# A change to a kernel

A Trainium2 kernel in Tile for eight cores. Each change is traced through the code before it is run; then its result is given, and at the end why.

## The inputs

From the reference program:

~~~python
D_MODEL = 1024
BATCH = 1
SEQ = 256
DEPTH = 1
MEM_LEN = 256
D_RNN = D_MODEL
LRU_HEADS = 16
LRU_HEAD_DIM = D_RNN // LRU_HEADS
LRU_CONV = 4
LRU_C = 8.0
D_CONV = D_MODEL
CONF_KERNEL = 31
N_BRANCH = 2
D_IN = 2 * D_RNN + 2 * D_CONV + N_BRANCH * D_MODEL
XA_HEADS = 4
XA_HEAD_DIM = D_MODEL // XA_HEADS
N_EXPERTS = 32
TOP_K = 4
D_EXPERT = D_MODEL
SWIGLU_ALPHA = 1.702
SWIGLU_LIMIT = 7.0
MOE_BLOCK = 256
NORM_EPS = 1e-5
kernel_name = "hybrid_rglru_conformer_xattn_moe_encoder"
~~~

The reference program's inputs, by name, type and shape, before any split over the cores:

~~~text
x: bfloat16 [1, 256, 1024]
mem: bfloat16 [1, 256, 1024]
norm_mix_g: bfloat16 [1, 1024]
w_in: bfloat16 [1, 1024, 6144]
b_branch_gate: bfloat16 [1, 2, 1024]
lru_conv_w: bfloat16 [1, 4, 1024]
lru_conv_b: bfloat16 [1, 1024]
lru_w_a: bfloat16 [1, 2, 16, 64, 64]
lru_b_a: bfloat16 [1, 2, 1024]
lru_w_i: bfloat16 [1, 2, 16, 64, 64]
lru_b_i: bfloat16 [1, 2, 1024]
lru_lambda: bfloat16 [1, 2, 1024]
w_rnn_out: bfloat16 [1, 1024, 1024]
conf_dw_w: bfloat16 [1, 31, 1024]
conf_dw_b: bfloat16 [1, 1024]
conf_ln_g: bfloat16 [1, 1024]
conf_ln_b: bfloat16 [1, 1024]
w_conf_out: bfloat16 [1, 1024, 1024]
w_out: bfloat16 [1, 1024, 1024]
norm_xa_g: bfloat16 [1, 1024]
norm_mem_g: bfloat16 [1, 1024]
xa_w_q: bfloat16 [1, 1024, 1024]
xa_w_kv: bfloat16 [1, 1024, 2048]
xa_w_o: bfloat16 [1, 1024, 1024]
norm_ffn_g: bfloat16 [1, 1024]
router_w: bfloat16 [1, 1024, 32]
router_b: bfloat16 [1, 32]
exp_w_up: bfloat16 [1, 32, 1024, 2048]
exp_b_up: bfloat16 [1, 32, 2048]
exp_w_down: bfloat16 [1, 32, 1024, 1024]
exp_b_down: bfloat16 [1, 32, 1024]
final_norm_g: bfloat16 [1024]
~~~

## The kernel

This version passes the check below. Parts that the changes do not touch are left out, as marked.

~~~python
import concourse.bass as bass
from concourse import mybir
BF = mybir.dt.bfloat16
F32 = mybir.dt.float32
I32 = mybir.dt.int32
AF = mybir.ActivationFunctionType
ALU = mybir.AluOpType
AX = mybir.AxisListType
ALL = ("core_a", "core_b", "hbm")
RG = [list(range(8))]
EPS = 1e-5
DEBUG = ""
NRING = 6
SLOT = 4096
NTMP = 12
CAP = 64
DEPTH = 4
def input_shard_spec():
    col = (None, None, ALL)
    return {
        "b_branch_gate": col,
        "lru_conv_w": col,
        "lru_conv_b": (None, ALL),
        "lru_w_a": (None, None, ALL, None, None),
        "lru_b_a": col,
# ... lines 26 to 46 left out
def kernel(tc, ins, outs):
    nc = tc.nc
    V, S, G, T = nc.vector, nc.scalar, nc.gpsimd, nc.tensor
    out = outs[0]
    def dep(a, b):
        tc.add_manual_dep(
            a.ins, b.ins.name,
            mybir.DependencyInfo(mybir.DependencyClass.Sync, mybir.DependencyReason.DATA),
            reason="bounded load queue")
    with tc.sbuf_pool(name="cst", bufs=1) as cp, tc.sbuf_pool(name="tmp", bufs=NTMP) as tp, tc.sbuf_pool(name="big", bufs=1) as bp:
        names = [0]
        def sb(shape, dt=F32, pool=cp):
            names[0] += 1
            return pool.tile(shape, dt, name=f"t{names[0]}")
        def tmp(shape, dt=F32):
            return tp.tile(shape, dt, name="tmp")
        def at(off, shape, dt=BF):
            names[0] += 1
            return bp.tile(shape, dt, name=f"b{names[0]}", offset=int(off))
        M1 = [i * SLOT for i in range(9)]
        M2 = [(9 + i) * SLOT for i in range(7)]
        M3 = [(16 + i) * SLOT for i in range(4)]
        RS = [(20 + i) * SLOT for i in range(NRING)]
        st_sb, stg = sb([128, 4]), sb([128, 8, 4])
        yr, yrg = sb([128, 512], BF), at(M3[0], [128, 8, 512])
        sl, slg = [sb([128, 256], BF) for _ in range(2)], [at(M3[2 + a], [128, 8, 256]) for a in range(2)]
        x2p, x2g = [sb([128, 97]) for _ in range(2)], [sb([128, 8, 97]) for _ in range(2)]
        part, rec = sb([128, 2, 1024], BF), sb([128, 8, 2, 128], BF)
        x3p, x3g = sb([128, 130]), sb([128, 8, 130])
        mgo, x1p, oo = ([sb([128, w], d) for _ in range(2)] for w, d in ((256, BF), (129, F32), (256, BF)))
        ident = sb([128, 128], BF)
        G.memset(ident[:], 0.0)
        G.affine_select(out=ident[:], in_=ident[:], compare_op=ALU.not_equal, fill=1.0, base=0,
                        pattern=[[-1, 128]], channel_multiplier=1)
        mhalf = sb([128, 4])
        V.memset(mhalf[:], -0.5)
        pid = nc.sync.partition_id()
        xt = at(M1[3], [128, 2, 1024])
        nc.sync.dma_start(out=xt[:], in_=ins["x"][0].rearrange("(a p) f -> p a f", p=128))
        R1, R2 = sb([64, 128], BF), sb([32, 128], BF)
        V.memset(R1[32:64, :], 0.0)
        V.memset(R2[:], 0.0)
        row = {}
        n = 0
        for nm, ap, cnt, eng in (
            ("dw", ins["conf_dw_w"][0], 31, 1),
            ("gmix", ins["norm_mix_g"][0].rearrange("(k p) -> k p", p=128), 8, 1),
            ("cw", ins["lru_conv_w"][0], 4, 1), ("cb", ins["lru_conv_b"][:, :], 1, 1),
            ("ba", ins["lru_b_a"][0], 2, 0), ("bi", ins["lru_b_i"][0], 2, 0), ("lam", ins["lru_lambda"][0], 2, 0),
            ("db", ins["conf_dw_b"][:, :], 1, 0), ("lg", ins["conf_ln_g"][:, :], 1, 0),
            ("lb", ins["conf_ln_b"][:, :], 1, 0), ("bg", ins["b_branch_gate"][0], 2, 0),
            ("gxa", ins["norm_xa_g"][:, :], 1, 0), ("gff", ins["norm_ffn_g"][:, :], 1, 0),
            ("gmem", ins["norm_mem_g"][0].rearrange("(k p) -> k p", p=128), 8, 0),
        ):
            if nm == "ba":
                n = 64
            row[nm] = (n, cnt, ap)
            if eng:
                S.dma_start(out=R1[n:n + cnt, :], in_=ap)
            n += cnt
        S.activation(sb([128, 1])[:], mhalf[:, 0:1], AF.Tanh)
        def small(*nms):
            for nm in nms:
                n, c, ap = row[nm]
                nc.sync.dma_start(out=R2[n - 64:n - 64 + c, :], in_=ap)
        wbd = at(M1[6] + 8960, [128, 4, 128])
        G.memset(wbd[:], 0.0)
        def gatew(gi, nm):
            for h in range(2):
                nc.sync.dma_start(
                    out=wbd[h * 64:(h + 1) * 64, gi:gi + 2, h * 64:(h + 1) * 64],
                    in_=ins[nm][0, :, h].rearrange("z i j -> i z j"))
        wi = at(M1[0], [128, 6, 8, 128])
        wv_in = ins["w_in"][0].rearrange("(k p) (s f) -> p s k f", p=128, s=6)
        def load_wi(s):
            nc.sync.dma_start(out=wi[:, s], in_=wv_in[:, s, :, bass.ds(pid * 128, 128)])
        load_wi(3)
        load_wi(2)
        gatew(0, "lru_w_a")
        load_wi(0)
        gatew(2, "lru_w_i")
        small("ba", "bi")
        load_wi(1)
        small("lam", "db", "lg")
        load_wi(4)
        small("lb", "bg")
        load_wi(5)
        small("gmem", "gxa", "gff")
        pidv = nc.vector.partition_id()
        memt = at(M2[0], [128, 2, 1024])
        nc.sync.dma_start(out=memt[:], in_=ins["mem"][0].rearrange("(a p) f -> p a f", p=128))
        def colw(nm, off):
            t = at(off, [128, 8, 128])
            nc.sync.dma_start(out=t[:], in_=ins[nm][0].rearrange("(k p) f -> p k f", p=128))
            return t
        rw, rbr, fgr, bup, bdn = sb([128, 32], BF), sb([1, 32], BF), sb([1, 128], BF), sb([64, 128], BF), sb([4, 1024], BF)
# ... lines 143 to 146 left out
        nc.sync.dma_start(out=wk[:], in_=kvv[:, :, bass.ds((pid // 2) * 256, 256)])
        nc.sync.dma_start(out=rbr[:], in_=ins["router_b"][:, :])
        nc.sync.dma_start(out=wv[:], in_=kvv[:, :, bass.ds(pid * 128 + 1024, 128)])
        nc.sync.dma_start(out=fgr[:], in_=ins["final_norm_g"][:].rearrange("(o f) -> o f", o=1))
        wcf = colw("w_conf_out", M2[3] + 2048)
        nc.sync.dma_start(out=bup[:], in_=ins["exp_b_up"][0].rearrange("e (f p) -> (e f) p", p=128))
        wout = colw("w_out", M2[4])
        nc.sync.dma_start(out=bdn[:], in_=ins["exp_b_down"][0])
        nc.sync.dma_start(out=wq[:], in_=ins["xa_w_q"][0].rearrange("(k p) f -> p k f", p=128))
        wo = colw("xa_w_o", M2[4] + 2048)
        prev = []
        order = RS + [M2[0], M2[1], M2[2], M1[5], M1[8]] + M3 + [M2[3], M1[0], M1[1], M2[5], M2[6], M1[2], M1[3], M1[4], M2[4], M1[6], M1[7]]
        cnt = [0]
        def wtile():
            cnt[0] += 1
            return at(order[(cnt[0] - 1) % len(order)], [128, 2, 1024])
        def stream(t, src):
            for h in range(2):
                d = nc.sync.dma_start(out=t[:, h], in_=src[h])
                if len(prev) >= DEPTH:
                    dep(d, prev[-DEPTH])
                prev.append(d)
# ... lines 169 to 180 left out
        def stream_to(n_):
            while done[0] < min(n_, len(srcs)):
                t = wtile()
                kind, e, src = srcs[done[0]]
                stream(t, src)
                bank[kind][e].append(t)
                done[0] += 1
        def used():
            freed[0] += 1
            stream_to(freed[0] + len(order))
# ... lines 191 to 195 left out
        G.affine_select(out=tri[:], in_=tri[:], compare_op=ALU.is_ge, fill=0.0, base=0,
                        pattern=[[1, 128]], channel_multiplier=-1)
# ... lines 198 to 211 left out
        sem = list(cc.sems)
        def split(dst, src):
            S.copy(dst[:, 0], src)
            V.tensor_tensor(dst[:, 1], src, dst[:, 0], op=ALU.subtract)
        def gather(dst, src):
            s = sem.pop()
            nd = len(dst.shape)
            inc = cc.remote_dma_broadcast_einops(dst[:], src[:], remote_sem=s, repeat="R p f -> S p R f")
            cc.wait_inc(s, inc, acquire=[dst[:]])
        def pow_m05(dst, src, n_):
            G.tensor_tensor(dst, src, mhalf[:, 0:n_], op=ALU.pow)
        def rstd_of(ss, n_=2):
            t = sb([128, n_])
            r = sb([128, n_])
            V.tensor_scalar(t[:], ss, 1.0 / 1024, EPS, op0=ALU.mult, op1=ALU.add)
            pow_m05(r[:], t[:], n_)
            return r
# ... lines 229 to 231 left out
        def ps(shape, dt=F32):
            return pp.tile(shape, dt, name="ps")
        def mm(o, l, r, i, n_):
            T.matmul(o, l, r, start=(i == 0), stop=(i == n_ - 1))
        wrm = sb([128, 512], BF)
        V.memset(wrm[:], 0.0)
        pw = ps([128, 512])
        for _ in range(14):
            T.matmul(pw[:], wrm[:, 0:128], wrm[:], start=True, stop=True)
        vec = sb([128, 96])
        pv = ps([128, 64], BF)
        T.transpose(pv[:, 0:64], R1[:], ident[0:64, 0:64])
        V.tensor_copy(vec[:, 0:64], pv[:, 0:64])
        def vc(nm, i=0, w=1):
            return vec[:, row[nm][0] + i:row[nm][0] + i + w]
        hvec = sb([128, 96])
        def hv(nm, i=0, w=1):
            return hvec[:, row[nm][0] + i:row[nm][0] + i + w]
        vecb, hident, dg = sb([128, 64], BF), sb([128, 128], BF), at(M1[6], [128, 35, 128])
        sp, ch, nch = sb([128, 2]), sb([128, 2]), sb([128, 2])
        bro, rwf = sb([128, 160]), sb([128, 32])
        rb, fg = bro[:, 0:32], bro[:, 32:160]
        def prep_vectors():
            V.tensor_scalar(hident[:], ident[:], 0.5, None, op0=ALU.mult)
            V.tensor_copy(vecb[:], vec[:, 0:64])
            for j in range(16):
                S.activation(dg[:, j], hident[:], AF.Copy, scale=vc("dw", j))
            G.tensor_tensor(dg[:, 16:31], hident[:].unsqueeze(1).to_broadcast([128, 15, 128]),
                            vecb[:, 16:31].unsqueeze(2).to_broadcast([128, 15, 128]), op=ALU.mult)
            V.tensor_tensor(dg[:, 31:35], identf[:].unsqueeze(1).to_broadcast([128, 4, 128]),
                            vc("cw", 0, 4).unsqueeze(2).to_broadcast([128, 4, 128]), op=ALU.mult)
        def prep_lambda():
            pv2 = ps([128, 32], BF)
            T.transpose(pv2[:], R2[:], ident[0:32, 0:32])
            V.tensor_copy(vec[:, 64:96], pv2[:])
            V.tensor_scalar(hvec[:], vec[:], 0.5, None, op0=ALU.mult)
            u0, u1, u2, u3 = sb([128, 2]), sb([128, 2]), sb([128, 2]), sb([128, 2])
            V.tensor_scalar(u0[:], vc("lam", 0, 2), -1.0, None, op0=ALU.mult)
            V.tensor_tensor(u0[:], u0[:], vc("lam", 0, 2), op=ALU.max)
            S.activation(u1[:], u0[:], AF.Exp, scale=-1.0)
            V.tensor_scalar(u2[:], u1[:], 1.0, None, op0=ALU.add)
            S.activation(u3[:], u2[:], AF.Ln)
            V.tensor_scalar(u0[:], u2[:], -1.0, None, op0=ALU.add)
            V.tensor_tensor(u0[:], u1[:], u0[:], op=ALU.subtract)
            V.reciprocal(u2[:], u2[:])
            V.tensor_tensor(u0[:], u0[:], u2[:], op=ALU.mult)
            V.tensor_tensor(u3[:], u3[:], u0[:], op=ALU.add)
            V.tensor_scalar(u0[:], vc("lam", 0, 2), -1.0, 0.0, op0=ALU.mult, op1=ALU.max)
            V.tensor_tensor(sp[:], u0[:], u3[:], op=ALU.add)
            V.tensor_scalar(ch[:], sp[:], -4.0, None, op0=ALU.mult)
            V.tensor_scalar(nch[:], sp[:], 4.0, None, op0=ALU.mult)
        def prep_rows():
            pb = ps([128, 160])
            T.matmul(pb[:, 0:32], onesb[0:1, :], rbr[:], start=True, stop=True)
            T.matmul(pb[:, 32:160], onesb[0:1, :], fgr[:], start=True, stop=True)
            V.tensor_copy(bro[:], pb[:])
            V.tensor_copy(rwf[:], rw[:])
        def norm_stats(src):
            ss = sb([128, 2])
            junk, jv = tmp([128, 1024], BF), tmp([128, 1024], BF)
            V.tensor_tensor_reduce(out=jv[:], in0=src[:, 1], in1=src[:, 1], scale=1.0, scalar=0.0, op0=ALU.mult, op1=ALU.add, accum_out=ss[:, 1:2])
            S.activation(junk[:], src[:, 0], AF.Square, accum_out=ss[:, 0:1])
            return ss
        def norm_T(src, q, gname, o):
            p = ps([128, 4, 256], BF)
            for k in range(4):
                for a in range(2):
                    T.transpose(p[:, k, a * 128:(a + 1) * 128], src[:, a, (q * 4 + k) * 128:(q * 4 + k + 1) * 128], ident[:])
            return p
        def norm_split(p, ks, gname, o):
            for k in ks:
                for q in range(2):
                    S.activation(o[:, q * 4 + k, 0], p[q][:, k], AF.Copy, scale=vc(gname, q * 4 + k))
                for q in range(2):
                    kk = q * 4 + k
                    V.scalar_tensor_tensor(o[:, kk, 1], p[q][:, k], vc(gname, kk), o[:, kk, 0], op0=ALU.mult, op1=ALU.subtract)
        def bcast_rows(cols):
            w = cols.shape[1]
            p = ps([128, w * 128])
            for j in range(w):
                T.matmul(p[:, j * 128:(j + 1) * 128], cols[:, j:j + 1].to_broadcast([128, 128]), identf[:], start=True, stop=True)
            return p
        ET = mybir.EngineType
        order_cm = tc.manual_schedule(engines={ET.PE, ET.DVE, ET.Activation})
        order_cm.__enter__()
        ssx = norm_stats(xt)
        hT = at(M1[4], [128, 8, 2, 256])
        ph = [norm_T(xt, q, "gmix", hT) for q in range(2)]
        pwm = ps([128, 512])
        for _ in range(4):
            T.matmul(pwm[:], wrm[:, 0:128], wrm[:], start=True, stop=True)
        norm_split(ph, range(4), "gmix", hT)
        rx = rstd_of(ssx[:])
        rbc = sb([128, 256])
        korder = [(q * 4 + k, h) for k in range(4) for q in range(2) for h in range(2)]
        def zacc(p, s, lo=0, hi=16):
            for i in range(lo, hi):
                k, h = korder[i]
                mm(p[:], wi[:, s, k], hT[:, k, h], i, 16)
        def zout(p):
            o = tmp([128, 256])
            V.tensor_tensor(o[:], p[:], rbc[:], op=ALU.mult)
            return o
        pzg = ps([128, 256])
        zacc(pzg, 3)
        prb = bcast_rows(rx)
        S.copy(rbc[:], prb[:])
        prep_vectors()
        zg = zout(pzg)
        pzv = ps([128, 256])
        zacc(pzv, 2)
        thg = tmp([128, 256])
        S.activation(thg[:], zg[:], AF.Tanh, scale=0.5)
        zv = zout(pzv)
        pzr = ps([128, 256])
        zacc(pzr, 0)
        vf = tmp([128, 256])
        V.scalar_tensor_tensor(vf[:], thg[:], 1.0, zv[:], op0=ALU.add, op1=ALU.mult)
        split(vpad[:, :, 15:271], vf[:])
        zr = zout(pzr)
        split(xpad[:, :, 2:258], zr[:])
        pc, pxc = ps([128, 256]), ps([128, 256])
        xc, xcs = sb([128, 256]), sb([128, 2, 256], BF)
        pr, pi = ps([128, 2, 256]), ps([128, 2, 256])
        def conv(lo, hi):
            for j in range(lo, hi):
                mm(pc[:], dg[:, j // 2], vpad[:, j % 2, j // 2:j // 2 + 256], j, 62)
        conv(0, 16)
        for i in range(8):
            mm(pxc[:], dg[:, 31 + i // 2], xpad[:, i % 2, i // 2:i // 2 + 256], i, 8)
        V.tensor_scalar(xc[:], pxc[:], vc("cb"), None, op0=ALU.add)
        split(xcs, xc[:])
        conv(16, 26)
        for pz, w0 in ((pr, 0), (pi, 2)):
            for z in range(2):
                for q in range(2):
                    mm(pz[:, z], wbd[:, w0 + z], xcs[:, q], q, 2)
        conv(26, 32)
        prep_lambda()
        conv(32, 62)
        ssm = norm_stats(memt)
        thr, thi = tmp([128, 2, 256]), tmp([128, 2, 256])
        av, qv = tmp([128, 2, 256]), tmp([128, 2, 256])
        for z in range(2):
            S.activation(thr[:, z], pr[:, z], AF.Tanh, scale=0.5, bias=hv("ba", z))
        for z in range(2):
            S.activation(av[:, z], thr[:, z], AF.Exp, scale=ch[:, z:z + 1], bias=ch[:, z:z + 1])
        for z in range(2):
            S.activation(qv[:, z], thr[:, z], AF.Tanh, scale=nch[:, z:z + 1], bias=nch[:, z:z + 1])
        for z in range(2):
            S.activation(thi[:, z], pi[:, z], AF.Tanh, scale=0.5, bias=hv("bi", z))
        a2, uu = tmp([128, 2, 256]), tmp([128, 2, 256])
        G.tensor_tensor(a2[:], av[:], av[:], op=ALU.mult)
        for z in range(2):
            V.scalar_tensor_tensor(uu[:, z], thi[:, z], 1.0, xc[:], op0=ALU.add, op1=ALU.mult)
        V.scalar_tensor_tensor(a2[:], a2[:], 1.0, qv[:], op0=ALU.add, op1=ALU.mult)
        c2 = sb([128, 2, 256])
        V.tensor_scalar(c2[:, 0], pc[:], vc("db"), None, op0=ALU.add)
        S.activation(c2[:, 1], c2[:, 0], AF.Square)
        S.activation(a2[:], a2[:], AF.Sqrt)
        pzgr = ps([128, 256])
        zacc(pzgr, 1, 0, 8)
        pst = ps([128, 4])
        for a in range(2):
            for q in range(2):
                T.matmul(pst[:, 2 * q + a:2 * q + a + 1], c2[:, q, a * 128:(a + 1) * 128], onesf[:, 0:1], start=True, stop=True)
        zacc(pzgr, 1, 8, 16)
        V.tensor_copy(st_sb[:], pst[:])
        gather(stg, st_sb)
        V.scalar_tensor_tensor(uu[:], uu[:], 0.5, a2[:], op0=ALU.mult, op1=ALU.mult)
        hf, hb = tmp([128, 256]), tmp([128, 258])
        V.tensor_tensor_scan(hf[:], av[:, 0], uu[:, 0], 0.0, op0=ALU.mult, op1=ALU.add)
        zgr = zout(pzgr)
        V.tensor_tensor_scan(hb[:, 256:0:-1], av[:, 1, ::-1], uu[:, 1, ::-1], 0.0, op0=ALU.mult, op1=ALU.add)
        sg, tg, ge = tmp([128, 256]), tmp([128, 256]), tmp([128, 256])
        S.activation(sg[:], zgr[:], AF.Square)
        G.tensor_tensor(hf[:], hf[:], hb[:, 1:257], op=ALU.add)
        V.tensor_scalar(sg[:], sg[:], 0.044715, 1.0, op0=ALU.mult, op1=ALU.add)
        V.tensor_tensor(sg[:], sg[:], zgr[:], op=ALU.mult)
        S.activation(tg[:], sg[:], AF.Tanh, scale=0.7978845608028654)
        tg0, tg1 = sb([128, 256]), sb([128, 256])
        pz0, pz1 = ps([128, 256]), ps([128, 256])
        zacc(pz0, 4)
        zacc(pz1, 5)
        tot = sb([128, 4])
        V.tensor_reduce(tot[:], stg[:].rearrange("p r s -> p s r"), axis=AX.X, op=ALU.add)
        mv, ab = sb([128, 4]), sb([128, 4])
        V.tensor_scalar(mv[:], tot[:], 1.0 / 1024, None, op0=ALU.mult)
        mq = sb([128, 2])
        V.scalar_tensor_tensor(ge[:], tg[:], 1.0, zgr[:], op0=ALU.add, op1=ALU.mult)
        V.tensor_tensor(mq[:], mv[:, 0:2], mv[:, 0:2], op=ALU.mult)
        V.tensor_tensor(mq[:], mv[:, 2:4], mq[:], op=ALU.subtract)
        V.tensor_scalar(mq[:], mq[:], 0.0, EPS, op0=ALU.max, op1=ALU.add)
        pow_m05(ab[:, 0:2], mq[:], 2)
        V.scalar_tensor_tensor(hf[:], ge[:], 0.5, hf[:], op0=ALU.mult, op1=ALU.mult)
        split(yr[:].rearrange("p (h t) -> p h t", h=2), hf[:])
        V.scalar_tensor_tensor(ab[:, 2:4], mv[:, 0:2], -1.0, ab[:, 0:2], op0=ALU.mult, op1=ALU.mult)
        gather(yrg, yr)
        pab = bcast_rows(ab)
        z0 = zout(pz0)
        S.activation(tg0[:], z0[:], AF.Tanh, scale=0.5, bias=hv("bg", 0))
        H = [slice(a * 128, (a + 1) * 128) for a in range(2)]
        cn, thn = tmp([128, 256]), tmp([128, 256])
        V.tensor_tensor(cn[:], c2[:, 0], pab[:, 0:256], op=ALU.mult)
        V.tensor_tensor(cn[:], cn[:], pab[:, 256:512], op=ALU.add)
        S.activation(thn[:], cn[:], AF.Tanh, scale=hv("lg"), bias=hv("lb"))
        V.tensor_scalar(cn[:], cn[:], hv("lg"), hv("lb"), op0=ALU.mult, op1=ALU.add)
        for a in range(2):
            V.scalar_tensor_tensor(cn[:, H[a]], thn[:, H[a]], 1.0, cn[:, H[a]], op0=ALU.add, op1=ALU.mult)
            split(sl[a][:].rearrange("p (h t) -> p h t", h=2), cn[:, H[a]])
            gather(slg[a], sl[a])
        z1 = zout(pz1)
        S.activation(tg1[:], z1[:], AF.Tanh, scale=0.5, bias=hv("bg", 1))
        mT = at(M2[1], [128, 8, 2, 256])
        pm = [norm_T(memt, q, "gmem", mT) for q in range(2)]
        mr = rstd_of(ssm[:])
        norm_split(pm, (0, 1), "gmem", mT)
        def mm2(o, w, x, a=None):
            for k in range(16):
                c = (k % 2) * 256 if a is None else (k % 2) * 128
                mm(o[:], w[:, k // 2], x[:, k // 2, c:c + (256 if a is None else 128)], k, 16)
        pya = ps([128, 256])
        mm2(pya, wrnn, yrg)
        V.scalar_tensor_tensor(tg0[:], tg0[:], 1.0, pya[:], op0=ALU.add, op1=ALU.mult)
        xo = sb([128, 2, 128], BF)
        V.tensor_copy(xo[:], xt[:, :, bass.ds(pidv * 128, 128)])
        pxo = ps([128, 256], BF)
        for a in range(2):
            T.transpose(pxo[:, H[a]], xo[:, a], ident[:])
        xT = sb([128, 256])
        S.copy(xT[:], pxo[:])
        mbc = bcast_rows(mr)
        cc_cm.__exit__(None, None, None)
        mg, og = ([at(M + a * SLOT, [128, 8, 256]) for a in range(2)] for M in (M1[0], M1[6]))
        x1g = [at(M1[2] + a * 4128, [128, 8, 129], F32) for a in range(2)]
        cc_cm = tc.collective(replica_groups=RG, shared_outs=[t[:] for t in (*mg, *x1g, *og, *x2g, rec, x3g)], sems=10)
        cc = cc_cm.__enter__()
        sem = list(cc.sems)
        stream_to(NRING + 5)
        def merge(a):
            p = ps([128, 128])
            mm2(p, wcf, slg[a], a)
            V.scalar_tensor_tensor(tg1[:, H[a]], tg1[:, H[a]], 1.0, p[:], op0=ALU.add, op1=ALU.mult)
            V.tensor_tensor(tg0[:, H[a]], tg0[:, H[a]], tg1[:, H[a]], op=ALU.add)
            split(mgo[a][:].rearrange("p (h t) -> p h t", h=2), tg0[:, H[a]])
            gather(mg[a], mgo[a])
# ... lines 478 to 482 left out
        def keys(dt):
            p = ps([128, 256])
            for k in range(16):
                mm(p[:], wk[:, k // 2, dt * 128:(dt + 1) * 128], mT[:, k // 2, k % 2], k, 16)
            V.tensor_tensor(KT[:, dt], p[:], mbs[:], op=ALU.mult)
        def values():
            for mt in range(2):
                p = ps([128, 128])
                for k in range(16):
                    mm(p[:], mT[:, k // 2, k % 2, mt * 128:(mt + 1) * 128], wv[:, k // 2], k, 16)
                S.mul(Vm[:, mt], p[:], mr[:, mt:mt + 1])
# ... lines 494 to 529 left out
        for a in range(2):
# ... lines 531 to 541 left out
            PT = sb([128, 2, 128])
# ... lines 543 to 570 left out
        nm, es, ei, rs2 = sb([128, 2]), sb([128, 2]), sb([128, 2]), [None] * 2
        gate, mo, gatef = sb([128, 2, 4], BF), sb([128, 2, 4], BF), sb([128, 2, 4])
        for a in range(2):
# ... lines 574 to 580 left out
            V.tensor_copy(mo[:, a], msk[:, a, bass.ds(pidv * 4, 4)])
            V.tensor_scalar(nm[:, a:a + 1], m8[:, a, 0:1], -1.0, None, op0=ALU.mult)
            S.activation(ex[:, a], lgt[:, a], AF.Exp, bias=nm[:, a:a + 1])
        ppos = ps([128, 3, 4])
        T.matmul(ppos[:, 0], tri[:], mo[:, 0], start=True, stop=True)
        T.matmul(ppos[:, 1], onesb[:], mo[:, 0], start=True, stop=False)
        T.matmul(ppos[:, 1], tri[:], mo[:, 1], start=False, stop=True)
        T.matmul(ppos[:, 2], onesb[:], mo[:, 0], start=True, stop=False)
        T.matmul(ppos[:, 2], onesb[:], mo[:, 1], start=False, stop=True)
        posm = sb([128, 2, 4])
        V.tensor_tensor(posm[:], ppos[:, 0:2], mo[:], op=ALU.mult)
        Sel, SelW = sb([128, 2, 4, CAP], BF), sb([128, 2, 4, CAP], BF)
        for a in range(2):
            for e in range(4):
                V.tensor_scalar(Sel[:, a, e], iot[:], posm[:, a, e:e + 1], rs2[a][:], op0=ALU.is_equal, op1=ALU.mult)
        hg = sb([128, 8, 4 * CAP], BF)
        for k2 in range(4):
            p = ps([128, 2, 4 * CAP])
            for k in range(2):
                for a in range(2):
                    mm(p[:, k], x2g[a][:, k2 * 2 + k, 0:64].bitcast(BF), Sel[:, a].rearrange("p e c -> p (e c)"), a, 2)
            if k2 == 0:
                V.tensor_tensor(ex[:], ex[:], msk[:], op=ALU.mult)
# ... lines 604 to 609 left out
        for a in range(2):
            for e in range(4):
                V.tensor_scalar(SelW[:, a, e], iot[:], posm[:, a, e:e + 1], gatef[:, a, e:e + 1], op0=ALU.is_equal, op1=ALU.mult)
        pgt = ps([4, 256], BF)
        psw = ps([128, 2, 256], BF)
        for a in range(2):
            T.transpose(pgt[:, H[a]], gate[:, a], ident[:])
            for q in range(2):
                T.transpose(psw[:, q, H[a]], SelW[:, a, 2 * q:2 * q + 2].rearrange("p e c -> p (e c)"), ident[:])
        gT, SWT = sb([4, 256], BF), sb([128, 2, 256], BF)
        V.tensor_copy(gT[:], pgt[:])
        S.copy(SWT[:], psw[:])
        psA_cm.__exit__(None, None, None)
        psB_cm = tc.psum_pool(name="psB", bufs=1, reuse_waits="tile")
        pb2 = psB_cm.__enter__()
        acc = pb2.tile([128, 2, 1024], F32, name="acc")
        for a in range(2):
            for h in range(2):
                T.matmul(acc[:, a, h * 512:(h + 1) * 512], gT[:, a * 128:(a + 1) * 128], bdn[:, h * 512:(h + 1) * 512], start=True, stop=False)
        acts = [None] * 4
        def up(e):
            pg = pb2.tile([128, 8, CAP], F32, name="pg")
            pu = pb2.tile([128, 8, CAP], F32, name="pu")
            def reg(f):
                return (pg if f < 8 else pu)[:, f % 8]
            for f in range(16):
                T.matmul(reg(f), bup[:], ident[0:64, e * 16 + f:e * 16 + f + 1].to_broadcast([64, CAP]), start=(f % 8 == 0), stop=False)
            for k in range(8):
                w = wts[k][:].rearrange("p a b -> p (a b)")
                for f in range(16):
                    T.matmul(reg(f), w[:, f * 128:(f + 1) * 128], hg[:, k, e * CAP:(e + 1) * CAP], start=False, stop=(k == 7 and f % 8 == 7))
                used()
            g1, th, u1, t1_ = (tmp([128, 8, CAP]) for _ in range(4))
            act = acts[e] = tmp([128, 8, CAP], BF)
            V.tensor_scalar(g1[:], pg[:], 7.0, None, op0=ALU.min)
            S.activation(th[:], g1[:], AF.Tanh, scale=0.851)
            V.tensor_scalar(u1[:], pu[:], 7.0, -7.0, op0=ALU.min, op1=ALU.max)
            V.scalar_tensor_tensor(t1_[:], th[:], 1.0, g1[:], op0=ALU.add, op1=ALU.mult)
            V.scalar_tensor_tensor(act[:], u1[:], 1.0, t1_[:], op0=ALU.add, op1=ALU.mult)
        ysb = [sb([128, 8, 2, CAP], BF) for _ in range(2)]
        def down(e):
            py = pb2.tile([128, 8, CAP], F32, name="py")
            for f in range(8):
                w = wts[f // 2][:, f % 2]
                for c in range(8):
                    T.matmul(py[:, c], w[:, c * 128:(c + 1) * 128], acts[e][:, f], start=(f == 0 and c == 0), stop=(f == 7 and c == 7))
                if f % 2:
                    used()
            yp = ysb[e // 2]
            S.mul(yp[:, 0:4, e % 2], py[:, 0:4], 0.5)
            V.tensor_scalar(yp[:, 4:8, e % 2], py[:, 4:8], 0.5, None, op0=ALU.mult)
        def combine(q):
            pt = pb2.tile([128, 8, 128], BF, name="pt")
            for c in range(8):
                T.transpose(pt[:, c], ysb[q][:, c].rearrange("p e s -> p (e s)"), ident[:])
            y = sb([128, 1024], BF)
            S.copy(y[:, 0:512], pt[:, 0:4].rearrange("p c s -> p (c s)"))
            V.tensor_copy(y[:, 512:1024], pt[:, 4:8].rearrange("p c s -> p (c s)"))
            for h in range(2):
                for a in range(2):
                    T.matmul(acc[:, a, h * 512:(h + 1) * 512], SWT[:, q, H[a]], y[:, h * 512:(h + 1) * 512], start=False, stop=(q == 1))
        for kind, e in sched:
            wts = bank[kind][e]
            (up if kind == "u" else down)(e)
            if (kind, e) == ("d", 1):
                combine(0)
# ... lines 676 to 680 left out
        inc = cc.remote_dma_broadcast_einops(rec[:], part[:], remote_sem=s, rearrange="R p a (S c) -> S p R a c")
        cc.wait_inc(s, inc, acquire=[rec[:]])
        pf = pb2.tile([128, 2, 128], F32, name="pg")
        for r in range(8):
# ... lines 685 to 712 left out
~~~

## The check

Each version is built for the chip and then run in the instruction-level simulator with its race detector on. The run must end, and the outputs must be finite and agree with the reference within bounds. A version can fail by a data race, a semaphore race, a deadlock, NaN or inf, wrong values, a read of memory that it has not written, or a refusal by the build. The simulator fills memory that was never written with NaN and refuses most reads of bytes that still belong to an earlier tile. Tile gives a tile its slot at its first write; tiles of one tag take their slots in the order in which the code first writes them, while other ready work may be reordered; a deadlock over slots is found when the kernel is built.

## Change 1, to the kernel above

~~~diff
--- before.py
+++ after.py
@@ -10,7 +10,7 @@
 RG = [list(range(8))]
 EPS = 1e-5
 DEBUG = ""
-NRING = 6
+NRING = 4
 SLOT = 4096
 NTMP = 12
 CAP = 64
@@ -63,15 +63,16 @@
         def at(off, shape, dt=BF):
             names[0] += 1
             return bp.tile(shape, dt, name=f"b{names[0]}", offset=int(off))
-        M1 = [i * SLOT for i in range(9)]
-        M2 = [(9 + i) * SLOT for i in range(7)]
-        M3 = [(16 + i) * SLOT for i in range(4)]
-        RS = [(20 + i) * SLOT for i in range(NRING)]
+        BX = 0
+        M1 = [24832 + i * SLOT for i in range(9)]
+        M2 = [24832 + (9 + i) * SLOT for i in range(7)]
+        M3 = [24832 + (16 + i) * SLOT for i in range(4)]
+        RS = [24832 + (20 + i) * SLOT for i in range(NRING)]
         st_sb, stg = sb([128, 4]), sb([128, 8, 4])
         yr, yrg = sb([128, 512], BF), at(M3[0], [128, 8, 512])
         sl, slg = [sb([128, 256], BF) for _ in range(2)], [at(M3[2 + a], [128, 8, 256]) for a in range(2)]
         x2p, x2g = [sb([128, 97]) for _ in range(2)], [sb([128, 8, 97]) for _ in range(2)]
-        part, rec = sb([128, 2, 1024], BF), sb([128, 8, 2, 128], BF)
+        rec = sb([128, 8, 2, 128], BF)
         x3p, x3g = sb([128, 130]), sb([128, 8, 130])
         mgo, x1p, oo = ([sb([128, w], d) for _ in range(2)] for w, d in ((256, BF), (129, F32), (256, BF)))
         ident = sb([128, 128], BF)
@@ -83,32 +84,31 @@
         pid = nc.sync.partition_id()
         xt = at(M1[3], [128, 2, 1024])
         nc.sync.dma_start(out=xt[:], in_=ins["x"][0].rearrange("(a p) f -> p a f", p=128))
-        R1, R2 = sb([64, 128], BF), sb([32, 128], BF)
-        V.memset(R1[32:64, :], 0.0)
-        V.memset(R2[:], 0.0)
+        R0, R1, R2 = sb([8, 128], BF), sb([42, 128], BF), sb([15, 128], BF)
         row = {}
         n = 0
         for nm, ap, cnt, eng in (
-            ("dw", ins["conf_dw_w"][0], 31, 1),
-            ("gmix", ins["norm_mix_g"][0].rearrange("(k p) -> k p", p=128), 8, 1),
-            ("cw", ins["lru_conv_w"][0], 4, 1), ("cb", ins["lru_conv_b"][:, :], 1, 1),
-            ("ba", ins["lru_b_a"][0], 2, 0), ("bi", ins["lru_b_i"][0], 2, 0), ("lam", ins["lru_lambda"][0], 2, 0),
+            ("gmix", ins["norm_mix_g"][0].rearrange("(k p) -> k p", p=128), 8, R0),
+            ("dw", ins["conf_dw_w"][0], 31, R1),
+            ("cw", ins["lru_conv_w"][0], 4, R1), ("cb", ins["lru_conv_b"][:, :], 1, R1),
+            ("lam", ins["lru_lambda"][0], 2, R1), ("ba", ins["lru_b_a"][0], 2, R1), ("bi", ins["lru_b_i"][0], 2, R1),
             ("db", ins["conf_dw_b"][:, :], 1, 0), ("lg", ins["conf_ln_g"][:, :], 1, 0),
             ("lb", ins["conf_ln_b"][:, :], 1, 0), ("bg", ins["b_branch_gate"][0], 2, 0),
             ("gxa", ins["norm_xa_g"][:, :], 1, 0), ("gff", ins["norm_ffn_g"][:, :], 1, 0),
             ("gmem", ins["norm_mem_g"][0].rearrange("(k p) -> k p", p=128), 8, 0),
         ):
-            if nm == "ba":
-                n = 64
+            n = {"dw": 8, "db": 52}.get(nm, n)
             row[nm] = (n, cnt, ap)
             if eng:
-                S.dma_start(out=R1[n:n + cnt, :], in_=ap)
+                n0 = n - (0 if eng is R0 else 8)
+                S.dma_start(out=eng[n0:n0 + cnt, :], in_=ap)
+            if nm == "cb":
+                S.activation(sb([128, 1])[:], mhalf[:, 0:1], AF.Tanh)
             n += cnt
-        S.activation(sb([128, 1])[:], mhalf[:, 0:1], AF.Tanh)
         def small(*nms):
             for nm in nms:
                 n, c, ap = row[nm]
-                nc.sync.dma_start(out=R2[n - 64:n - 64 + c, :], in_=ap)
+                nc.sync.dma_start(out=R2[n - 52:n - 52 + c, :], in_=ap)
         wbd = at(M1[6] + 8960, [128, 4, 128])
         G.memset(wbd[:], 0.0)
         def gatew(gi, nm):
@@ -125,9 +125,8 @@
         gatew(0, "lru_w_a")
         load_wi(0)
         gatew(2, "lru_w_i")
-        small("ba", "bi")
         load_wi(1)
-        small("lam", "db", "lg")
+        small("db", "lg")
         load_wi(4)
         small("lb", "bg")
         load_wi(5)
@@ -155,7 +154,7 @@
         nc.sync.dma_start(out=wq[:], in_=ins["xa_w_q"][0].rearrange("(k p) f -> p k f", p=128))
         wo = colw("xa_w_o", M2[4] + 2048)
         prev = []
-        order = RS + [M2[0], M2[1], M2[2], M1[5], M1[8]] + M3 + [M2[3], M1[0], M1[1], M2[5], M2[6], M1[2], M1[3], M1[4], M2[4], M1[6], M1[7]]
+        order = RS + [M1[6], M1[7], M1[8]] + M1[0:6] + [M2[0]] + M3 + [M2[3], M2[1], M2[2], M2[5], M2[6], M2[4]]
         cnt = [0]
         def wtile():
             cnt[0] += 1
@@ -236,12 +235,11 @@
         wrm = sb([128, 512], BF)
         V.memset(wrm[:], 0.0)
         pw = ps([128, 512])
-        for _ in range(14):
-            T.matmul(pw[:], wrm[:, 0:128], wrm[:], start=True, stop=True)
         vec = sb([128, 96])
-        pv = ps([128, 64], BF)
-        T.transpose(pv[:, 0:64], R1[:], ident[0:64, 0:64])
-        V.tensor_copy(vec[:, 0:64], pv[:, 0:64])
+        def rows(R, n, lo):
+            p = ps([128, n], BF)
+            T.transpose(p[:], R[:], ident[0:n, 0:n])
+            V.tensor_copy(vec[:, lo:lo + n], p[:])
         def vc(nm, i=0, w=1):
             return vec[:, row[nm][0] + i:row[nm][0] + i + w]
         hvec = sb([128, 96])
@@ -253,24 +251,26 @@
         rb, fg = bro[:, 0:32], bro[:, 32:160]
         def prep_vectors():
             V.tensor_scalar(hident[:], ident[:], 0.5, None, op0=ALU.mult)
-            V.tensor_copy(vecb[:], vec[:, 0:64])
-            for j in range(16):
-                S.activation(dg[:, j], hident[:], AF.Copy, scale=vc("dw", j))
+            V.tensor_copy(vecb[:, 0:50], vec[:, 0:50])
+            V.tensor_scalar(hvec[:, 0:50], vec[:, 0:50], 0.5, None, op0=ALU.mult)
+            d0 = row["dw"][0] + 16
             G.tensor_tensor(dg[:, 16:31], hident[:].unsqueeze(1).to_broadcast([128, 15, 128]),
-                            vecb[:, 16:31].unsqueeze(2).to_broadcast([128, 15, 128]), op=ALU.mult)
+                            vecb[:, d0:d0 + 15].unsqueeze(2).to_broadcast([128, 15, 128]), op=ALU.mult)
+        def taps(js):
+            for j in js:
+                V.tensor_scalar(dg[:, j], hident[:], vc("dw", j), None, op0=ALU.mult)
+        def taps4():
             V.tensor_tensor(dg[:, 31:35], identf[:].unsqueeze(1).to_broadcast([128, 4, 128]),
                             vc("cw", 0, 4).unsqueeze(2).to_broadcast([128, 4, 128]), op=ALU.mult)
         def prep_lambda():
-            pv2 = ps([128, 32], BF)
-            T.transpose(pv2[:], R2[:], ident[0:32, 0:32])
-            V.tensor_copy(vec[:, 64:96], pv2[:])
-            V.tensor_scalar(hvec[:], vec[:], 0.5, None, op0=ALU.mult)
             u0, u1, u2, u3 = sb([128, 2]), sb([128, 2]), sb([128, 2]), sb([128, 2])
             V.tensor_scalar(u0[:], vc("lam", 0, 2), -1.0, None, op0=ALU.mult)
             V.tensor_tensor(u0[:], u0[:], vc("lam", 0, 2), op=ALU.max)
             S.activation(u1[:], u0[:], AF.Exp, scale=-1.0)
+            yield
             V.tensor_scalar(u2[:], u1[:], 1.0, None, op0=ALU.add)
             S.activation(u3[:], u2[:], AF.Ln)
+            yield
             V.tensor_scalar(u0[:], u2[:], -1.0, None, op0=ALU.add)
             V.tensor_tensor(u0[:], u1[:], u0[:], op=ALU.subtract)
             V.reciprocal(u2[:], u2[:])
@@ -280,6 +280,7 @@
             V.tensor_tensor(sp[:], u0[:], u3[:], op=ALU.add)
             V.tensor_scalar(ch[:], sp[:], -4.0, None, op0=ALU.mult)
             V.tensor_scalar(nch[:], sp[:], 4.0, None, op0=ALU.mult)
+            yield
         def prep_rows():
             pb = ps([128, 160])
             T.matmul(pb[:, 0:32], onesb[0:1, :], rbr[:], start=True, stop=True)
@@ -292,19 +293,19 @@
             V.tensor_tensor_reduce(out=jv[:], in0=src[:, 1], in1=src[:, 1], scale=1.0, scalar=0.0, op0=ALU.mult, op1=ALU.add, accum_out=ss[:, 1:2])
             S.activation(junk[:], src[:, 0], AF.Square, accum_out=ss[:, 0:1])
             return ss
-        def norm_T(src, q, gname, o):
-            p = ps([128, 4, 256], BF)
-            for k in range(4):
+        def norm_T(src):
+            pq = [ps([128, 2, 256], BF) for _ in range(4)]
+            for k in range(8):
                 for a in range(2):
-                    T.transpose(p[:, k, a * 128:(a + 1) * 128], src[:, a, (q * 4 + k) * 128:(q * 4 + k + 1) * 128], ident[:])
-            return p
-        def norm_split(p, ks, gname, o):
-            for k in ks:
-                for q in range(2):
-                    S.activation(o[:, q * 4 + k, 0], p[q][:, k], AF.Copy, scale=vc(gname, q * 4 + k))
-                for q in range(2):
-                    kk = q * 4 + k
-                    V.scalar_tensor_tensor(o[:, kk, 1], p[q][:, k], vc(gname, kk), o[:, kk, 0], op0=ALU.mult, op1=ALU.subtract)
+                    T.transpose(pq[k // 2][:, k % 2, a * 128:(a + 1) * 128], src[:, a, k * 128:(k + 1) * 128], ident[:])
+            return pq
+        def norm_split(pq, ks, gname, o):
+            for b in ks:
+                for i in range(2):
+                    S.activation(o[:, 2 * b + i, 0], pq[b][:, i], AF.Copy, scale=vc(gname, 2 * b + i))
+                for i in range(2):
+                    kk = 2 * b + i
+                    V.scalar_tensor_tensor(o[:, kk, 1], pq[b][:, i], vc(gname, kk), o[:, kk, 0], op0=ALU.mult, op1=ALU.subtract)
         def bcast_rows(cols):
             w = cols.shape[1]
             p = ps([128, w * 128])
@@ -316,18 +317,24 @@
         order_cm.__enter__()
         ssx = norm_stats(xt)
         hT = at(M1[4], [128, 8, 2, 256])
-        ph = [norm_T(xt, q, "gmix", hT) for q in range(2)]
-        pwm = ps([128, 512])
-        for _ in range(4):
-            T.matmul(pwm[:], wrm[:, 0:128], wrm[:], start=True, stop=True)
+        def warm(n):
+            p = ps([128, 512])
+            for _ in range(n):
+                T.matmul(p[:], wrm[:, 0:128], wrm[:], start=True, stop=True)
+        warm(4)
+        ph = norm_T(xt)
+        rows(R0, 8, 0)
+        warm(4)
+        rows(R1, 42, 8)
+        rx = rstd_of(ssx[:])
+        prep_vectors()
         norm_split(ph, range(4), "gmix", hT)
-        rx = rstd_of(ssx[:])
+        lam_steps = prep_lambda()
+        next(lam_steps)
         rbc = sb([128, 256])
-        korder = [(q * 4 + k, h) for k in range(4) for q in range(2) for h in range(2)]
         def zacc(p, s, lo=0, hi=16):
             for i in range(lo, hi):
-                k, h = korder[i]
-                mm(p[:], wi[:, s, k], hT[:, k, h], i, 16)
+                mm(p[:], wi[:, s, i // 2], hT[:, i // 2, i % 2], i, 16)
         def zout(p):
             o = tmp([128, 256])
             V.tensor_tensor(o[:], p[:], rbc[:], op=ALU.mult)
@@ -335,19 +342,24 @@
         pzg = ps([128, 256])
         zacc(pzg, 3)
         prb = bcast_rows(rx)
+        next(lam_steps)
         S.copy(rbc[:], prb[:])
-        prep_vectors()
+        taps(range(0, 6))
         zg = zout(pzg)
         pzv = ps([128, 256])
         zacc(pzv, 2)
         thg = tmp([128, 256])
         S.activation(thg[:], zg[:], AF.Tanh, scale=0.5)
+        taps(range(6, 14))
         zv = zout(pzv)
+        vf = tmp([128, 256])
+        V.scalar_tensor_tensor(vf[:], thg[:], 1.0, zv[:], op0=ALU.add, op1=ALU.mult)
         pzr = ps([128, 256])
         zacc(pzr, 0)
-        vf = tmp([128, 256])
-        V.scalar_tensor_tensor(vf[:], thg[:], 1.0, zv[:], op0=ALU.add, op1=ALU.mult)
         split(vpad[:, :, 15:271], vf[:])
+        taps(range(14, 16))
+        taps4()
+        next(lam_steps)
         zr = zout(pzr)
         split(xpad[:, :, 2:258], zr[:])
         pc, pxc = ps([128, 256]), ps([128, 256])
@@ -366,10 +378,7 @@
             for z in range(2):
                 for q in range(2):
                     mm(pz[:, z], wbd[:, w0 + z], xcs[:, q], q, 2)
-        conv(26, 32)
-        prep_lambda()
-        conv(32, 62)
-        ssm = norm_stats(memt)
+        conv(26, 62)
         thr, thi = tmp([128, 2, 256]), tmp([128, 2, 256])
         av, qv = tmp([128, 2, 256]), tmp([128, 2, 256])
         for z in range(2):
@@ -385,10 +394,17 @@
         for z in range(2):
             V.scalar_tensor_tensor(uu[:, z], thi[:, z], 1.0, xc[:], op0=ALU.add, op1=ALU.mult)
         V.scalar_tensor_tensor(a2[:], a2[:], 1.0, qv[:], op0=ALU.add, op1=ALU.mult)
+        S.activation(a2[:], a2[:], AF.Sqrt)
+        V.scalar_tensor_tensor(uu[:], uu[:], 0.5, a2[:], op0=ALU.mult, op1=ALU.mult)
+        hf, hb = tmp([128, 256]), tmp([128, 258])
+        V.tensor_tensor_scan(hf[:], av[:, 0], uu[:, 0], 0.0, op0=ALU.mult, op1=ALU.add)
+        rows(R2, 15, 52)
         c2 = sb([128, 2, 256])
         V.tensor_scalar(c2[:, 0], pc[:], vc("db"), None, op0=ALU.add)
         S.activation(c2[:, 1], c2[:, 0], AF.Square)
-        S.activation(a2[:], a2[:], AF.Sqrt)
+        V.tensor_tensor_scan(hb[:, 256:0:-1], av[:, 1, ::-1], uu[:, 1, ::-1], 0.0, op0=ALU.mult, op1=ALU.add)
+        G.tensor_tensor(hf[:], hf[:], hb[:, 1:257], op=ALU.add)
+        V.tensor_scalar(hvec[:, 52:67], vec[:, 52:67], 0.5, None, op0=ALU.mult)
         pzgr = ps([128, 256])
         zacc(pzgr, 1, 0, 8)
         pst = ps([128, 4])
@@ -398,14 +414,9 @@
         zacc(pzgr, 1, 8, 16)
         V.tensor_copy(st_sb[:], pst[:])
         gather(stg, st_sb)
-        V.scalar_tensor_tensor(uu[:], uu[:], 0.5, a2[:], op0=ALU.mult, op1=ALU.mult)
-        hf, hb = tmp([128, 256]), tmp([128, 258])
-        V.tensor_tensor_scan(hf[:], av[:, 0], uu[:, 0], 0.0, op0=ALU.mult, op1=ALU.add)
         zgr = zout(pzgr)
-        V.tensor_tensor_scan(hb[:, 256:0:-1], av[:, 1, ::-1], uu[:, 1, ::-1], 0.0, op0=ALU.mult, op1=ALU.add)
         sg, tg, ge = tmp([128, 256]), tmp([128, 256]), tmp([128, 256])
         S.activation(sg[:], zgr[:], AF.Square)
-        G.tensor_tensor(hf[:], hf[:], hb[:, 1:257], op=ALU.add)
         V.tensor_scalar(sg[:], sg[:], 0.044715, 1.0, op0=ALU.mult, op1=ALU.add)
         V.tensor_tensor(sg[:], sg[:], zgr[:], op=ALU.mult)
         S.activation(tg[:], sg[:], AF.Tanh, scale=0.7978845608028654)
@@ -414,18 +425,18 @@
         zacc(pz0, 4)
         zacc(pz1, 5)
         tot = sb([128, 4])
+        mv, ab, mq = sb([128, 4]), sb([128, 4]), sb([128, 2])
+        ssm = norm_stats(memt)
+        V.scalar_tensor_tensor(ge[:], tg[:], 1.0, zgr[:], op0=ALU.add, op1=ALU.mult)
         V.tensor_reduce(tot[:], stg[:].rearrange("p r s -> p s r"), axis=AX.X, op=ALU.add)
-        mv, ab = sb([128, 4]), sb([128, 4])
         V.tensor_scalar(mv[:], tot[:], 1.0 / 1024, None, op0=ALU.mult)
-        mq = sb([128, 2])
-        V.scalar_tensor_tensor(ge[:], tg[:], 1.0, zgr[:], op0=ALU.add, op1=ALU.mult)
         V.tensor_tensor(mq[:], mv[:, 0:2], mv[:, 0:2], op=ALU.mult)
         V.tensor_tensor(mq[:], mv[:, 2:4], mq[:], op=ALU.subtract)
         V.tensor_scalar(mq[:], mq[:], 0.0, EPS, op0=ALU.max, op1=ALU.add)
         pow_m05(ab[:, 0:2], mq[:], 2)
         V.scalar_tensor_tensor(hf[:], ge[:], 0.5, hf[:], op0=ALU.mult, op1=ALU.mult)
+        V.scalar_tensor_tensor(ab[:, 2:4], mv[:, 0:2], -1.0, ab[:, 0:2], op0=ALU.mult, op1=ALU.mult)
         split(yr[:].rearrange("p (h t) -> p h t", h=2), hf[:])
-        V.scalar_tensor_tensor(ab[:, 2:4], mv[:, 0:2], -1.0, ab[:, 0:2], op0=ALU.mult, op1=ALU.mult)
         gather(yrg, yr)
         pab = bcast_rows(ab)
         z0 = zout(pz0)
@@ -443,7 +454,7 @@
         z1 = zout(pz1)
         S.activation(tg1[:], z1[:], AF.Tanh, scale=0.5, bias=hv("bg", 1))
         mT = at(M2[1], [128, 8, 2, 256])
-        pm = [norm_T(memt, q, "gmem", mT) for q in range(2)]
+        pm = norm_T(memt)
         mr = rstd_of(ssm[:])
         norm_split(pm, (0, 1), "gmem", mT)
         def mm2(o, w, x, a=None):
@@ -462,8 +473,8 @@
         S.copy(xT[:], pxo[:])
         mbc = bcast_rows(mr)
         cc_cm.__exit__(None, None, None)
-        mg, og = ([at(M + a * SLOT, [128, 8, 256]) for a in range(2)] for M in (M1[0], M1[6]))
-        x1g = [at(M1[2] + a * 4128, [128, 8, 129], F32) for a in range(2)]
+        mg, og = ([at(M + a * SLOT, [128, 8, 256]) for a in range(2)] for M in (BX, BX + 8192))
+        x1g = [at(BX + 16384 + a * 4128, [128, 8, 129], F32) for a in range(2)]
         cc_cm = tc.collective(replica_groups=RG, shared_outs=[t[:] for t in (*mg, *x1g, *og, *x2g, rec, x3g)], sems=10)
         cc = cc_cm.__enter__()
         sem = list(cc.sems)
@@ -589,11 +600,11 @@
         T.matmul(ppos[:, 2], onesb[:], mo[:, 1], start=False, stop=True)
         posm = sb([128, 2, 4])
         V.tensor_tensor(posm[:], ppos[:, 0:2], mo[:], op=ALU.mult)
-        Sel, SelW = sb([128, 2, 4, CAP], BF), sb([128, 2, 4, CAP], BF)
+        Sel, SelW = at(BX + 16384, [128, 2, 4, CAP]), at(BX + 17408, [128, 2, 4, CAP])
         for a in range(2):
             for e in range(4):
                 V.tensor_scalar(Sel[:, a, e], iot[:], posm[:, a, e:e + 1], rs2[a][:], op0=ALU.is_equal, op1=ALU.mult)
-        hg = sb([128, 8, 4 * CAP], BF)
+        hg = at(BX, [128, 8, 4 * CAP])
         for k2 in range(4):
             p = ps([128, 2, 4 * CAP])
             for k in range(2):
@@ -616,7 +627,7 @@
             T.transpose(pgt[:, H[a]], gate[:, a], ident[:])
             for q in range(2):
                 T.transpose(psw[:, q, H[a]], SelW[:, a, 2 * q:2 * q + 2].rearrange("p e c -> p (e c)"), ident[:])
-        gT, SWT = sb([4, 256], BF), sb([128, 2, 256], BF)
+        gT, SWT = sb([4, 256], BF), at(BX + 18432, [128, 2, 256])
         V.tensor_copy(gT[:], pgt[:])
         S.copy(SWT[:], psw[:])
         psA_cm.__exit__(None, None, None)
@@ -646,7 +657,8 @@
             V.tensor_scalar(u1[:], pu[:], 7.0, -7.0, op0=ALU.min, op1=ALU.max)
             V.scalar_tensor_tensor(t1_[:], th[:], 1.0, g1[:], op0=ALU.add, op1=ALU.mult)
             V.scalar_tensor_tensor(act[:], u1[:], 1.0, t1_[:], op0=ALU.add, op1=ALU.mult)
-        ysb = [sb([128, 8, 2, CAP], BF) for _ in range(2)]
+        ysb = [at(BX + 4096 + q * 2048, [128, 8, 2, CAP]) for q in range(2)]
+        part = at(BX + 12288, [128, 2, 1024])
         def down(e):
             py = pb2.tile([128, 8, CAP], F32, name="py")
             for f in range(8):
@@ -662,7 +674,7 @@
             pt = pb2.tile([128, 8, 128], BF, name="pt")
             for c in range(8):
                 T.transpose(pt[:, c], ysb[q][:, c].rearrange("p e s -> p (e s)"), ident[:])
-            y = sb([128, 1024], BF)
+            y = at(BX + 8192 + q * 2048, [128, 1024])
             S.copy(y[:, 0:512], pt[:, 0:4].rearrange("p c s -> p (c s)"))
             V.tensor_copy(y[:, 512:1024], pt[:, 4:8].rearrange("p c s -> p (c s)"))
             for h in range(2):
~~~

### Trace

1. Hunks in order.
   - NRING goes from 6 to 4. `BX = 0` is added; M1, M2, M3 and RS move up by 24832 bytes in the `big` pool.
   - `part` leaves the constant pool. R1/R2 become R0 [8], R1 [42], R2 [15]; both memsets go.
   - The row table is renumbered; lam, ba and bi now load on the ACT queue; the Tanh preload moves.
   - `order` is rewritten. The 14 warm-up matmuls go, and `rows` replaces the single transpose.
   - The taps are split over `taps`/`taps4`; `prep_lambda` becomes a generator.
   - `norm_T`/`norm_split` use four PSUM tiles per input; `zacc` takes natural order.
   - Sqrt, scans, `rows(R2)`, `hvec` halves and `norm_stats(memt)` move.
   - mg, og, x1g go to BX; Sel, SelW, hg, SWT, ysb, part and y overlay BX.

2. Row numbers, since the memsets that covered gaps are removed. gmix has n=0, cnt 8. "dw" forces n=8: rows 8–38. cw 39–42, cb 43, lam 44–45, ba 46–47, bi 48–49, end 50. With `n0 = n - 8`, R1 rows are 0–41: exactly 42, none unwritten. "db" forces 52: db 52, lg 53, lb 54, bg 55–56, gxa 57, gff 58, gmem 59–66. R2 rows are 0–14. `small` covers db, lg, lb, bg, gmem, gxa, gff, hence all 15. No row stays NaN.

3. Columns read. `rows(R0, 8, 0)` writes vec 0–7, `rows(R1, 42, 8)` writes 8–49, `rows(R2, 15, 52)` writes 52–66. `hvec[:, 0:50]` and `vecb[:, 0:50]` follow the first two. `d0` = 8+16 = 24, so `vecb[:, 24:39]` gives taps 16–30, matching dg 16–30. Columns 50–51 are unwritten; does anything read them? The two hvec writes take 0:50 and 52:67, so nothing printed does.

4. Are the transposes legal? R0: in [8,128], identity [8,8], out [128,8] bf16. R1 gives 42 columns, R2 gives 15, an odd count. The Trainium skill's PSUM page says a 2-byte transpose writes words of two slots, and an odd count zeroes the half-word after the last element. The tile starts a word and elements 0–13 pair up; element 14 lands in its own low half, with a zero in slot 15. The tile owns a whole padded bank and the copy reads 0–14, so no value is lost. Whether the builder objects to an odd count is not shown by any line.

5. hv and vc timing. `hv("ba")` (46) and `hv("bi")` (48) are read by thr and thi; their hvec write is in `prep_vectors`, well before. `vc("db")` is read by c2, right after `rows(R2...)`. `hv("bg")`, `hv("lg")`, `hv("lb")` come after `hvec[:, 52:67]`. `vc("gmem")` in `norm_split(pm...)` also follows. `vc("gmix")` follows `rows(R0...)`.

6. The generator. The first `next` runs to Exp, the second to Ln, the third to `nch` and the last yield; there are three calls and three yields, so no StopIteration. ch and nch are written before `zr`, long before the av and qv activations.

7. Taps before conv. `range(0,6)`, `range(6,14)`, `range(14,16)` give dg 0–15 on VectorE; `taps4` gives 31–34; GpSimd gives 16–30 from SBUF operands only. All are emitted before `conv(0, 16)`, so Tile records the read-after-write edges. The VectorE scalar is an fp32 [128,1] column, legal with a bf16 stream.

8. PSUM banks under manual order. Could a first write need a bank whose last reader is later in program order? Start: warm 1, pq 4, R0's p, second warm, R1's p: 8 tiles even with none released, and warm 1 and R0's p have their last use before R1's. Each pq is [128,2,256] bf16, 1024 bytes, one padded bank. Then `norm_split` consumes all four before pzg. Middle: pc, pxc, pr, pi; pxc is read before pr; pr and pi are read before `rows(R2)`. Late: pz0, pz1 and pab are read before `norm_T(memt)` takes four; `norm_split(pm, (0, 1))` drains tiles 0 and 1 entirely, leaving two live, as many as the old pair. The pool's bufs line is left out. `pw` is now never written, so it never takes a slot.

9. Tmp slots, 12 of one tag. Recurrence: thr, av, qv, thi, a2, uu is 6 at most. Then av, a2, uu, hf; then av, uu, hf, hb. At the moved `norm_stats(memt)`: hf, zgr, sg, tg, plus jv and junk: 6; ge makes one more. Later z0, cn, thn, z1 add little. It never nears 12, so no slot cycle.

10. Engine order for moved instructions. DVE runs the hf scan, then the `rows(R2)` copy, c2, then the hb scan. The R2 copy waits on a PE transpose, which follows `conv(26, 62)`; nothing in that conv waits on the hf scan. The R2 DMAs sit on the sync queue before memt and have no compute dependency. uu is completed before both scans; the GpSimd add follows hb. `hb[:, 1:257]` is just what the reversed scan writes. `norm_stats(memt)` ahead of the `tot` reduce needs only memt's DMA. No cycle.

11. `norm_split` indices: b=0..3, i=0..1 gives kk 0..7; `norm_T` puts k in `pq[k // 2][:, k % 2]`, so kk=5 is pq[2][1] on both sides. `zacc` uses i//2 and i%2: 16 terms with start at 0 and stop at 15; the 0–8 / 8–16 split on pzgr still closes. Left-out calls with the remaining ks (2, 3) would cover mT; they are not printed.

12. BX bytes. mg 0–4096–8192, og 8192–12288–16384, x1g 16384–20512–24640, below 24832. Overlays: hg 0–4096, ysb 4096–8192, y 8192–12288, part 12288–16384, Sel 16384–17408, SelW 17408–18432, SWT 18432–19456. None of the late seven overlaps another. The earlier owners are merge, attention and x1 gathers; x2g feeds hg from its own tile. Could a peer still be writing mg, og or x1g? `cc.wait_inc(s, inc, acquire=[dst[:]])` precedes local reads, so every arriving write is counted before the local readers that gate the overlay. The readers of og and x1g are in left-out lines; nothing printed reads them after the overlays.

13. Space: `big` grows from 26·4096 = 106496 to 24832 + 24·4096 = 123136, +16640. Removed from the constant pool: part 4096, Sel and SelW 2048, hg 4096, SWT 1024, ysb 4096, two y 4096: 19456. R0 adds 256. Net smaller by 2560 bytes.

14. The weight order. Counts: 4+3+6+1+4+6 = 24, every slot once. `stream_to(NRING + 5)` = 9: RS 0–3, M1[6..8], M1[0], M1[1]. dg and wbd (M1[6], 9984 bytes) end with the convs; wi (12288 bytes, M1[0..2]) ends with `zacc(pz1, 5)`. Both are over by then. M1[3] xt ends at the xo copy; hT M1[4..5] ends with pz1. M2[0] memt ends with its transposes. mT's M2[1..2] and the late M2 weights come last. `used()` calls `stream_to(freed + 24)`: the first use frees RS[0], and load 25 goes exactly there; a middle trip, use 12, releases order[11] for load 36; the last of 48 loads needs use 24. Nothing asks for a slot still awaiting a later load. The nine early loads exceed the eight tiles `up(0)` consumes, and `wts` is a growing list.

15. Weighing. No step leads to a failure. The riskiest new accesses are the BX overlays on collective destinations, closed by the `wait_inc` acquire and by disjoint ranges; next is the odd 15-column transpose, closed by its whole-bank tile and the 0–14 read. Remaining doubt lies in the left-out readers of x1g, og and pm. The forecast is a pass.

Verdict before the run: it passes the check (chance of passing: 82 in 100).

### Result

The version passed the check.

## Why change 1 passed

A near version produced NaN or inf:

~~~text
concourse.bass_interp.WorkerFailure: Worker process crashed during simulation: 1 (exit code 1), 2 (exit code 1), 3 (exit code 1), 4 (exit code 1), 5 (exit code 1), 6 (exit code 1), 7 (exit code 1), 8 (exit code 1)
Worker 1 raised bass_rust.NonfiniteError: ps_284 has 256 nan elements, 4.545454545454546%
(The other workers' errors are in this exception's `raised`, and on stderr.)
~~~

From that version to this one:

~~~diff
--- before.py
+++ after.py
@@ -85,5 +85,5 @@
         xt = at(M1[3], [128, 2, 1024])
         nc.sync.dma_start(out=xt[:], in_=ins["x"][0].rearrange("(a p) f -> p a f", p=128))
-        R0, R1, R2 = sb([8, 128], BF), sb([44, 128], BF), sb([16, 128], BF)
+        R0, R1, R2 = sb([8, 128], BF), sb([42, 128], BF), sb([15, 128], BF)
         row = {}
         n = 0
@@ -252,6 +252,6 @@
         def prep_vectors():
             V.tensor_scalar(hident[:], ident[:], 0.5, None, op0=ALU.mult)
-            V.tensor_copy(vecb[:], vec[:, 0:64])
-            V.tensor_scalar(hvec[:, 0:52], vec[:, 0:52], 0.5, None, op0=ALU.mult)
+            V.tensor_copy(vecb[:, 0:50], vec[:, 0:50])
+            V.tensor_scalar(hvec[:, 0:50], vec[:, 0:50], 0.5, None, op0=ALU.mult)
             d0 = row["dw"][0] + 16
             G.tensor_tensor(dg[:, 16:31], hident[:].unsqueeze(1).to_broadcast([128, 15, 128]),
@@ -326,5 +326,5 @@
         rows(R0, 8, 0)
         warm(4)
-        rows(R1, 44, 8)
+        rows(R1, 42, 8)
         rx = rstd_of(ssx[:])
         prep_vectors()
@@ -399,5 +399,5 @@
         hf, hb = tmp([128, 256]), tmp([128, 258])
         V.tensor_tensor_scan(hf[:], av[:, 0], uu[:, 0], 0.0, op0=ALU.mult, op1=ALU.add)
-        rows(R2, 16, 52)
+        rows(R2, 15, 52)
         c2 = sb([128, 2, 256])
         V.tensor_scalar(c2[:, 0], pc[:], vc("db"), None, op0=ALU.add)
@@ -405,5 +405,5 @@
         V.tensor_tensor_scan(hb[:, 256:0:-1], av[:, 1, ::-1], uu[:, 1, ::-1], 0.0, op0=ALU.mult, op1=ALU.add)
         G.tensor_tensor(hf[:], hf[:], hb[:, 1:257], op=ALU.add)
-        V.tensor_scalar(hvec[:, 52:68], vec[:, 52:68], 0.5, None, op0=ALU.mult)
+        V.tensor_scalar(hvec[:, 52:67], vec[:, 52:67], 0.5, None, op0=ALU.mult)
         pzgr = ps([128, 256])
         zacc(pzgr, 1, 0, 8)
~~~

The place most easily broken is the packing of the small vectors into R0, R1 and R2, because the change deletes `V.memset(R1[32:64, :], 0.0)` and `V.memset(R2[:], 0.0)`. From then on every row that a transpose reads must be loaded by a DMA.

The rows match exactly. R1 gets 31+4+1+2+2+2 = 42 rows and is `sb([42, 128], BF)`. R2 gets 1+1+1+2+1+1+8 = 15 rows and is `sb([15, 128], BF)`. The later block reads stay within the columns so filled: `vec[:, 0:50]`, for `vecb` and for `hvec`, and `vec[:, 52:67]`.

The near version declared 44 and 16 rows, so two rows of R1 and one of R2 were never written and held the simulator's NaN. Its message fits `rows(R1, 44, 8)`: 256 NaN elements are two columns on 128 partitions, and 4.545…% is 2/44. So `ps_284` has 5632 elements, which is 128 × 44: the shape of that transpose's PSUM tile and of no other printed `ps` tile. R2's one row would give 128 elements, 1/16; that second failure is not run. The near version also copied `vec[:, 0:64]` into `vecb` before anything had written columns 52–63, a further read of unwritten memory that the same diff removes. In the kernel before the change, the memsets covered the unloaded rows.

The rule, that never-written memory holds NaN, comes from the check's description; the message shows a NaN in PSUM stops the run.

The trace in hindsight. The forecast was right. Step 2 decided it: it recounted R1 to "exactly 42, none unwritten" and R2 to 15, the row counts in which the near version differs. Step 3 closed the reads of columns 50–51.

Step 8's "Then `norm_split` consumes all four before pzg" speaks of x; for memt `norm_split(pm, (0, 1), ...)` drains two, as the same step says later. For x it holds.

Step 12's "every arriving write is counted before the local readers" holds because wait_inc makes this core's later accesses of the acquired buffers wait for the count; its claim about og and x1g rests on left-out readers. Step 14's "48 loads" rests on left-out lists, though eight uses in `up` and four in `down` for four experts agree with it; its growing `wts` is printed in `bank[kind][e].append(t)`.

The pass settles step 4's doubt about the builder and an odd 15-column transpose; the chip is not run.

To carry over. When a change removes the memset of a staging tile that DMAs fill row by row, add up the loaded rows and compare them with the tile's declared rows and with every transpose and slice that reads them.
